# A change to a kernel

A Trainium2 kernel in raw Bass. Each change is traced through the code before it is run; then its result is given, and at the end why.

## The inputs

From the reference program:

~~~python
D_MODEL = 1024
BATCH = 1
SEQ = 256
DEPTH = 2
D_FF = 2816
CHUNK = 128
A_GROUPS = 8
A_GROUP_DIM = 128
A_WIDTH = A_GROUPS * A_GROUP_DIM
B_HEAD_DIM = 64
B_WIDTH = D_MODEL
B_HEADS = B_WIDTH // B_HEAD_DIM
DECAY_LORA = 64
AAA_LORA = 64
MV_LORA = 32
GATE_WIDTH = 2 * D_MODEL
SHIFT_WIDTH_FIRST = 3 * B_WIDTH + DECAY_LORA + AAA_LORA
SHIFT_WIDTH_REST = SHIFT_WIDTH_FIRST + MV_LORA
IN_WIDTH_FIRST = GATE_WIDTH + 2 * A_WIDTH + SHIFT_WIDTH_FIRST
IN_WIDTH_REST = GATE_WIDTH + 2 * A_WIDTH + SHIFT_WIDTH_REST
NORM_EPS = 1e-6
LN_EPS = 1e-5
GN_EPS = 64e-5
_first_inputs = first_inputs
_narrow_inputs = first_inputs
GRID_W = 64
CTX_LEN = 256
N_MIXERS = 3
HEAD_DIM = 64
ROPE_BASE = 10000.0
ROPE_PAIRS_PER_AXIS = HEAD_DIM // 4
Q_BLOCK = 128
NEG_INF = -1e30
DIFF_HEADS = D_MODEL // (2 * HEAD_DIM)
NA_HEADS = D_MODEL // HEAD_DIM
NA_KH_MAX = 8
NA_KW = 16
SWA_HEADS = D_MODEL // HEAD_DIM
SWA_KV_HEADS = SWA_HEADS // 4
SWA_WINDOW = 128
CONV_W = 3
def setup_inputs(seed=0):
    out = dict(first_inputs(seed))
    for name, value in second_inputs(seed + 1).items():
        if name != "x":
            out[name + "_2"] = value
    return out
def setup_inputs(seed=0):
    import zlib
    import numpy as np
    out = dict(_drawn_inputs(seed))
    spreads = {}
    factors = {'ada_b_2': 2.918,
     'norm_mix_2': 5.543,
     'ffn_conv_b_2': 7.887,
     'a_subln_2': 5.155,
     'b_rpb_2': 4.207}
    for name, (base, spread) in spreads.items():
        noise = np.random.default_rng([zlib.crc32(name.encode()), seed]).standard_normal(out[name].shape)
        drawn = base * np.exp(spread * noise) if base else spread * noise
        out[name] = __import__('jax').numpy.asarray(drawn.astype(out[name].dtype))
    for name, factor in factors.items():
        out[name] = (out[name] * factor).astype(out[name].dtype)
    return out
~~~

## The kernel

This version passes the check below. Parts that the changes do not touch are left out, as marked.

~~~python
from contextlib import ExitStack, contextmanager
import numpy as np
import concourse.bass as bass
from concourse import mybir
F32 = mybir.dt.float32
F32R = mybir.dt.float32r
ACT = mybir.ActivationFunctionType
ALU = mybir.AluOpType
AX = mybir.AxisListType
P = 128
D = 1024
T = 256
NT = T // P
# ... lines 14 to 16 left out
LORA = 64
MV = 32
CHUNK = 64
HEADS = 16
HD = 64
# ... lines 22 to 32 left out
C_PAIR_T = C_LEVEL + 5 * CHUNK
C_ID64 = C_PAIR_T + CHUNK
C_CHUNK = C_ID64 + CHUNK
C_SEL = C_CHUNK + 2
NCONST = C_SEL + 8
def constants():
    a = np.arange(P)
    row, col = a[:, None], a[None, :]
    same = row // CHUNK == col // CHUNK
    i, j = a[:, None] % CHUNK, np.arange(CHUNK)[None, :]
# ... lines 43 to 49 left out
    for n in range(6):
        m = (i >> (n + 1) == j >> (n + 1)) & (i >> n & 1 == 1) & (j >> n & 1 == 0)
        if n:
            out[:, C_LEVEL + CHUNK * (n - 1):C_LEVEL + CHUNK * n] = m | (i == j)
    out[:, C_PAIR_T:C_PAIR_T + CHUNK] = ((j >> 1 == i >> 1) & (j & 1 == 1) & (i & 1 == 0)) | (i == j)
    out[:, C_ID64:C_ID64 + CHUNK] = i == j
    for c in range(2):
        out[:, C_CHUNK + c] = (a // CHUNK == c) * np.float32(-DECAY)
# ... lines 58 to 63 left out
    ar = (t // 64).astype(np.float32)[:, None] * inv
# ... lines 65 to 81 left out
    plan, at = {}, 0
# ... lines 83 to 101 left out
def projections(l):
    parts = (Q_PART, K_PART, V_PART)
    streams = ((0, parts), (1, (K_PART, V_PART))) if l else ((1, parts), (0, parts))
    return [(s, part, half) for s, which in streams for part in which for half in range(2)]
def turned_after(l):
    order = projections(l)
    out = [[] for _ in order]
    for j, (s, part, half) in enumerate(order):
        if part != V_PART:
            out[j + 1].append((s, part, (2 * half, 2 * half + 1)))
# ... lines 112 to 116 left out
    def next(self, view, k=1):
        if self.i is None:
            self.base[view] = self.base.get(view, 0) + k
            return self.base[view]
        self.local[view] = self.local.get(view, 0) + k
        return self.i * self.per[view] + (self.base.get(view, 0) + self.local[view])
# ... lines 123 to 131 left out
def build(nc, wstream, wada, vecs, cols, consts, x_in, ctx_in, mus, lora_wa, lora_v, wst, convw, cc, lam,
          toe, rope, window, out, mod_scr, vfirst_scr):
    ctx = ExitStack()
    with ctx:
        top = nc.sbuf_base
        base = (top + 63) // 64 * 64
        place = {"at": base}
        def sb(name, shape, dt=F32, at=None):
            size = 4 * int(np.prod(shape[1:]))
            if at is None:
                at = place["at"]
                place["at"] += (size + 31) // 32 * 32
# ... lines 144 to 146 left out
        ring = place["at"]
# ... lines 148 to 150 left out
        X = sb("X", [P, NT, D])
# ... lines 152 to 164 left out
        arena = place["at"]
        KB = 1024
        def ar(name, kib, shape, dt=F32):
            return sb(name, shape, dt, at=arena + int(kib * KB))
# ... lines 169 to 174 left out
        R, K, V = ar("R", 0, [P, NT, D]), ar("K", 8, [P, NT, D]), ar("V", 16, [P, NT, D])
        KK, AA = ar("KK", 24, [P, NT, D]), ar("AA", 32, [P, NT, D])
# ... lines 177 to 181 left out
        PREV = ar("PREV", 85, [P, 2, NT, 512])
        DIF = ar("DIF", 40, [P, NT, 512])
        VF = ar("VF", 72, [P, NT, D])
        ADAS = ar("ADAS", 89, [P, 2, 512])
        A0, EX = ar("A0", 60, [P, D]), ar("EX", 56, [P, 2, D])
        GTT = ar("GTT", 77, [CHUNK, P])
        CC_IN, CC = ar("CC_IN", 93, [P, 2 * KT]), ar("CC", 93.5, [P, 2 * KT])
# ... lines 189 to 196 stand in the diff
        SQ = ar("SQ", 56, [P, NT, D])
        XC = ar("XC", 0, [P, NT, D])
        QTX, QTC = ar("QTX", 8, [P, KT, T]), ar("QTC", 16, [P, KT, T])
        KTT = ar("KTT", 24, [P, KT, 2 * T])
        VV = ar("VV", 40, [P, 4, D])
        PR = ar("PR", 76, [P, 2, 2, 512])
        AT = ar("AT", 84, [P, 2, 512])
# ... lines 204 to 212 left out
        DIAG = ar("DIAG", 60, [P, NT, P])
        RB_X, DIAG_X = ar("RB_X", 8, [P, T]), ar("DIAG_X", 9, [P, NT, P])
        XN_C = ar("XN_C", 8, [P, NT, D])
        OUTS = (XN, XN_C)
        US = ar("US", 52, [P, 2, NT, 512])
        CV = ar("CV", 76, [P, 2, 4, T])
        HV = ar("HV", 84, [P, 2, 2, T])
        CW = ar("CW", 88, [P, 4, 2 * FT])
        ACC = [ctx.enter_context(nc.psum_tensor(f"ACC{i}", [P, NT, 512], F32)) for i in range(2)]
        TP = [ctx.enter_context(nc.psum_tensor(f"TP{i}", [P, 512], F32)) for i in range(2)]
        M = [ctx.enter_context(nc.psum_tensor(f"M{i}", [P, 512], F32)) for i in range(2)]
        A4 = [ACC[0][:, 0, :], ACC[0][:, 1, :], ACC[1][:, 0, :], ACC[1][:, 1, :]]
        MOD_BANK = (TP[0], A4[0], A4[1])
        names = ["land0", "land1", "ada_land0", "ada_land1", "ada_land2", "ada_land3",
                 "ada_land4", "ada_land5", "ada_land6", "ada_land7", "ada_used", "ada_copied", "ada_sum", "gt_ready", "gt_copied", "bc0", "bc1", "a0_land", "hi_ready", "lo_ready",
                 "unit_done", "acc_ready", "acc_free0", "acc_free1", "tp_ready", "tp_free0", "tp_free1",
                 "tf_ready", "hi_feat", "feat_ready", "xn_ready", "ss_ready", "rs_ready", "sil_ready",
                 "hid_ready", "bc_free", "phase_done", "p_ready", "mix_done", "shift0", "shift1", "zero_ready",
                 "mu_land", "lora_tanh", "lora_tr", "pre_ready", "sig_ready", "vsig_ready", "asig_ready",
                 "gn_done", "r_done", "bonus_ready", "merge_done", "res_ready", "x_half", "diag_ready", "norm_ready",
# ... lines 233 to 239 stand in the diff
                 "o_ready", "o_copied", "o_free", "sc_free", "bias0", "bias1", "bias2", "bias_ready",
                 "bias_free", "win_land", "u_copy", "cv_ready", "cv_conv", "sg_ready", "hv_ready", "out_ready",
                 "out_land", "half_ready"]
        sem = {n: ctx.enter_context(nc.semaphore(n)) for n in names}
        block = ctx.enter_context(nc.Block())
        def row(v):
            return vecs[v:v + 1, :].broadcast_to([P, D])
        def whole(t):
            return t[:, :, :].rearrange("p t n -> p (t n)")
        def heads(t):
            return t[:, :, :].rearrange("p t (h d) -> p (t h) d", d=HD)
        def shifted(l, n):
            if n == 0:
                return LOR[:, :, 0:SHIFT[l] - 3 * D], SHIFT[l] - 3 * D, 3 * D
            half = (n - 1) % 2
            return (R, K, V)[(n - 1) // 2][:, :, 512 * half:512 * half + 512], 512, 512 * (n - 1)
# ... lines 256 to 261 stand in the diff
        ROOT_AT, SCALE_AT, TURN_AT = 17, 18, 20
        def ident(n=P):
            return K_[0:n, C_ID:C_ID + n]
        def diag_of(s, first):
            return DIAG_X if first and s == 0 else DIAG
        def rates_of(s, first):
            return RB_X[:, :] if first and s == 0 else RB[:, s, :]
# ... lines 269 to 301 left out
        def _(pe):
# ... lines 303 to 307 left out
            def mm(*a, **k):
                return pe.matmul(*a, skip_group_check=True, **k)
            def unit_wide(h_hi, h_lo, part, width=512, tiles=NT, mid=None):
                pe.wait_ge(sem["lo_ready"], c.next("lo_ready"))
                s, acc = st["u"] % SPLIT, ACC[st["b"] % 2]
                for k in range(4):
                    if k == 2 and part == 0 and mid:
                        mid()
                    cols_ = slice(512 * k, 512 * k + width)
                    for t in range(tiles):
                        a = h_hi[:, 4 * part + k, P * t:P * t + P]
                        al = h_lo[:, 4 * part + k, P * t:P * t + P]
                        mm(acc[:, t, 0:width], a, w_hi[:, s, cols_], start=part == 0 and k == 0, stop=False)
                        mm(acc[:, t, 0:width], a, w_lo[:, s, cols_], start=False, stop=False)
                        last = mm(acc[:, t, 0:width], al, w_hi[:, s, cols_], start=False, stop=part == 1 and k == 3)
# ... lines 323 to 333 left out
            def down_part(j, k, n):
                s = (st["u"] + j) % SPLIT
                acc = ACC[(st["b"] + n) % 2]
                cols_ = slice(1024 * k + 512 * n, 1024 * k + 512 * n + 512)
                for t in range(NT):
                    a, al = (z[:, 2 * j + k, P * t:P * t + P] for z in (FT_hi, FT_lo))
                    first, end = j == 0 and k == 0, j == FT // 2 - 1 and k == 1
                    mm(acc[:, t, :], a, w_hi[:, s, cols_], start=first, stop=False)
                    mm(acc[:, t, :], a, w_lo[:, s, cols_], start=False, stop=False)
                    last = mm(acc[:, t, :], al, w_hi[:, s, cols_], start=False, stop=end)
# ... lines 344 to 369 left out
            def turn(src, n, dst=None, k0=0):
                pe.wait_ge(sem[f"tp_free{st['tp'] % 2}"], c.next(f"tp_free{st['tp'] % 2}"))
                bank = TP[st["tp"] % 2]
                for k in range(n):
                    for t in range(NT):
                        last = pe.transpose(bank[:, (NT * k + t) * P:(NT * k + t + 1) * P],
# ... lines 376 to 394 left out
            def row_rates(s, first=False):
                pe.wait_ge(sem["diag_ready"], c.next("diag_ready"))
                for t in range(NT):
                    last = mm(M[s][:, P * t:P * t + P], K_[:, C_ONE:C_ONE + P], diag_of(s, first)[:, t, :],
# ... lines 399 to 426 left out
            def mixer(l):
# ... lines 428 to 432 left out
                bank = TP[st["tp"] % 2]
                for t in range(NT):
                    last = pe.transpose(bank[:, P * t:P * t + P], LOR[:, t, 0:P], ident())
                if l:
                    for t in range(NT):
                        last = pe.transpose(bank[0:MV, T + P * t:T + P * t + P], LOR[:, t, P:P + MV], ident())
# ... lines 439 to 444 left out
                def up(w, part):
                    for t in range(NT):
                        pe.wait_ge(sem[f"acc_free{st['b'] % 2}"], c.next(f"acc_free{st['b'] % 2}"))
                        for n in range(2):
                            last = mm(ACC[st["b"] % 2][:, n, :], LORT[:, part, P * t:P * t + P],
# ... lines 450 to 452 left out
                def sums(t, tri):
# ... lines 454 to 456 left out
                    for n in range(2):
                        last = mm(ACC[st["b"] % 2][:, n, :], K_[:, tri:tri + P], T1[:, t, 512 * n:512 * n + 512],
# ... lines 459 to 469 left out
                sums(0, C_TRIX)
                sums(0, C_TRI)
                mod_units(l, 4, 6)
                sums(1, C_TRIX)
                for t in range(NT):
                    for q in range(KT):
                        last = mm(M[0][:, 4 * q + 2 * t:4 * q + 2 * t + 2], T1[:, t, P * q:P * q + P],
# ... lines 477 to 479 left out
                sums(1, C_TRI)
# ... lines 481 to 487 left out
                if l:
                    pe.transpose(M[0][0:CHUNK, 0:P], GT[:, :, :, :, :].rearrange("p l w s k -> p (l w s k)"),
# ... lines 490 to 492 left out
                features(R, "r_done")
                pe.wait_ge(sem["va_ready"], c.next("va_ready"))
                for t in range(NT):
                    pe.wait_ge(sem[f"acc_free{st['b'] % 2}"], c.next(f"acc_free{st['b'] % 2}"))
                    for g in range(8):
                        last = mm(ACC[st["b"] % 2][:, g // 4, P * (g % 4):P * (g % 4) + P], WST[:, g, :],
# ... lines 499 to 512 left out
            def mod_units(l, a, b):
                for n in range(a, b):
                    group, k = divmod(n, 8)
                    bank = MOD_BANK[group]
                    pe.wait_ge(sem[f"ada_land{n % ADA_SLOTS}"], c.next(f"ada_land{n % ADA_SLOTS}", 16))
                    for j in range(4):
                        last = mm(bank[32 * j:32 * j + 32, :], CB[:, k, :],
                                  ADW[:, ada_slot(l, n), 512 * j:512 * j + 512], start=k == 0, stop=k == 7)
# ... lines 521 to 527 stand in the diff
                              K_[:, C_SEL:C_SEL + 8], start=True, stop=True)
                last.then_inc(sem["ada_sum"], 1)
            def wkv_parallel(l, g, t):
                for p in range(4):
                    if p >= 2:
                        pe.wait_ge(sem["abt_ready"], c.next("abt_ready"))
                    for n, src in enumerate((KK, R, AA, K)):
                        last = pe.transpose(TP[p % 2][:, P * n:P * n + P],
                                            src[:, t, P * (4 * g + p):P * (4 * g + p) + P], ident())
                    last.then_inc(sem["turned_ready"], 1)
                for pair in range(2):
# ... lines 539 to 541 left out
                    for p in (2 * pair, 2 * pair + 1):
                        for b in range(2):
                            at = 256 * (p % 2) + P * b
                            for tok in CHUNKS:
                                for hb, of in enumerate(CHUNKS):
                                    last = mm(M[hb][tok, at:at + P].rearrange("p (a n) -> p a n", a=2),
                                              ABT[of, p, 2 + b, tok], ABT[of, p, 0:2, tok], start=True, stop=True)
# ... lines 549 to 556 left out
                for h in range(2):
                    pe.wait_ge(sem["xt_ready"], c.next("xt_ready"))
                    for n in range(4):
                        for tok in CHUNKS:
                            last = mm(TP[h][tok, CHUNK * n:CHUNK * n + CHUNK], XX[tok, 4 * h + n, 1, :],
                                      K_[tok, C_ID64:C_ID64 + CHUNK], start=True, stop=True)
                    last.then_inc(sem["u_ready"], 1)
# ... lines 564 to 572 stand in the diff
                        for n in range(4):
                            for tok in CHUNKS:
# ... lines 575 to 590 stand in the diff
                for ch, rows in enumerate(CHUNKS):
                    if t == 0 and ch == 0:
# ... lines 593 to 620 stand in the diff
                pe.wait_ge(sem["s_done"], c.next("s_done"))
            def project(l):
                turned = turned_after(l)
                for j, (s, _, _) in enumerate(projections(l)):
                    if j == 6:
                        need_features()
                    block_wide(*((HB_hi, HB_lo) if s else (HA_hi, HA_lo)), fresh=j == 0)
# ... lines 628 to 633 left out
            def scores(n, s, q, hp):
                keys = slice(T, 2 * T) if s else slice(0, 2 * T)
                for hb in range(2):
                    rows = slice(HD * hb, HD * hb + HD)
                    pe.wait_ge(sem["sc_free"], c.next("sc_free"))
                    mm(A4[2 * (n % 2) + hb][:, 0:keys.stop - keys.start], (QTC if s else QTX)[rows, hp, P * q:P * q + P],
                       KTT[rows, hp, keys], start=True, stop=True).then_inc(sem["sc_ready"], 1)
            def turn_probs(n, s, heads_):
                nk = 2 if s else 4
                pe.wait_ge(sem["mix_ready"], c.next("mix_ready"))
                for hb in range(heads_):
                    pe.wait_ge(sem[f"tp_free{st['tp'] % 2}"], c.next(f"tp_free{st['tp'] % 2}"))
                    for k in range(nk):
                        last = pe.transpose(TP[st["tp"] % 2][:, P * k:P * k + P],
# ... lines 648 to 650 left out
            def values(n, s, hp, heads_):
                nk, w = 2 if s else 4, P // heads_
                pe.wait_ge(sem["o_free"], c.next("o_free"))
                for hb in range(heads_):
                    pe.wait_ge(sem["at_ready"], c.next("at_ready"))
                    for k in range(nk):
                        kt = k if s == 0 else 2 + k
                        last = mm(M[n % 2][:, w * hb:w * hb + w], AT[:, st["at"] % 2, P * k:P * k + P],
# ... lines 659 to 700 left out
            def conv_ffn(l, s):
# ... lines 702 to 715 left out
                if l == 0:
                    other = X if s else XC
                    next(d), next(d)
                    normed_half(other, 1 - s, 0)
                    next(d), next(d)
                    normed_half(other, 1 - s, 1)
# ... lines 722 to 740 left out
        class Side:
# ... lines 742 to 755 left out
            def pair(self):
                self.b += 1
                return ACC[(self.b - 1) % 2]
            def bank(self):
                self.tp += 1
                return TP[(self.tp - 1) % 2]
# ... lines 762 to 772 left out
        def tile(b, h, k, dyn):
            at = FT * h + 2 * b + k
            return slice(at, at + 1) if dyn is None else bass.ds(dyn * 4 + at, 1)
        @block.scalar
        def _(act):
# ... lines 778 to 782 left out
            def split(n):
                for _ in range(min(n, NUNITS - e.u)):
# ... lines 785 to 788 left out
                    act.activation(w_hi[:, s, :], unit, ACT.Copy).then_inc(sem["hi_ready"], 1)
# ... lines 790 to 800 left out
            def raw_features(late=1):
                e.skip_turns(4)
                for g in range(KT // 2):
# ... lines 804 to 806 left out
                    act.activation(HA_hi[:, 2 * g:2 * g + 2, :].rearrange("p k n -> p (k n)"), TF[:, g % 2, :],
                                   ACT.Copy).then_inc(sem["hi_feat"], 1)
# ... lines 809 to 831 left out
            def feature_hi(dst, gain=None):
                act.wait_ge(sem["tp_ready"], c.next("tp_ready"))
                bank = e.bank()[:, :].rearrange("p (k n) -> p k n", n=T)
                if gain is None:
                    act.activation(dst, bank, ACT.Copy).then_inc(sem["hi_feat"], 1)
                else:
                    act.activation(dst, bank, ACT.Identity, scale=gain).then_inc(sem["hi_feat"], 1)
# ... lines 839 to 881 left out
            def mod_copy(l, group):
                act.wait_ge(sem["ada_used"], ADA_UNITS * l + 8 * group + 8)
                act.activation(ADAS[:, group % 2, :], MOD_BANK[group][:, :], ACT.Copy).then_inc(sem["ada_copied"], 1)
            def wkv(l, n):
                for p in range(4):
                    act.wait_ge(sem["turned_ready"], c.next("turned_ready"))
                    act.activation(ABT[:, p, :, :].rearrange("p a n -> p (a n)"), TP[p % 2][:, :], ACT.Copy) \
# ... lines 889 to 891 left out
                for h in range(2):
                    act.wait_ge(sem["u_ready"], c.next("u_ready"))
                    act.activation(XX[:, 4 * h:4 * h + 4, 0, :], TP[h][:, 0:256].rearrange("p (n x) -> p n x", n=4),
                                   ACT.Copy).then_inc(sem["x_ready"], 1)
                for j in range(1, 6):
                    for h in range(2):
                        act.wait_ge(sem["u_ready"], c.next("u_ready"))
                        if j < 5:
# ... lines 900 to 906 stand in the diff
                        act.wait_ge(sem["ada_used"], ADA_UNITS * l + 16 + 4 * (n - 2) + 2 * (j - 1))
# ... lines 908 to 917 stand in the diff
                w = SHIFT[l] - 3 * D
                evacuate(LOR[:, :, 0:w], "p_ready", width=w)
                evacuate(cols(R, 0), "p_ready")
                if l == 0:
                    act.wait_ge(sem["lam_ready"], c.next("lam_ready"))
                    act.activation(ST[:, 20:22], ST[:, 18:20], ACT.Exp).then_inc(sem["lam_exp"], 1)
# ... lines 924 to 926 left out
                    act.activation(CB[:, :, :].rearrange("p k (s n) -> p k s n", s=2),
                                   CC[:, :].rearrange("p (k s) -> p k s", s=2).unsqueeze(3).broadcast_to([P, KT, 2, 16]),
                                   ACT.Copy).then_inc(sem["cc_ready"], 1)
                evacuate(cols(R, 1), "p_ready")
# ... lines 931 to 935 left out
                bank = e.bank()
                for part in range(2):
                    rows = slice(LORA * part, LORA * part + LORA)
                    last = act.activation(LORT[rows, part, :], bank[rows, 0:T], ACT.Copy)
                if l:
                    last = act.activation(LORT[0:MV, 2, :], bank[0:MV, T:2 * T], ACT.Copy)
# ... lines 942 to 944 left out
                evacuate(cols(V, 0), "p_ready", ahead=0)
                evacuate(cols(V, 1), "p_ready", ahead=0)
                root(32)
                act.wait_ge(sem["mix_done"], 7 * l + 6)
                for src, name in ([(AA, "vsig_ready")] if l else []) + [(T1, "sig_ready"), (AA, "asig_ready")]:
# ... lines 950 to 967 left out
                act.activation(GAM[:, :], M[0][:, 0:32], ACT.Exp)
# ... lines 969 to 1000 left out
            def project(l):
# ... lines 1002 to 1009 left out
                for j, (s, part, half) in enumerate(projections(l)):
                    if part == V_PART:
                        act.wait_ge(sem["unit_done"], e.reached())
                        acc = e.pair()
                        act.activation(VV[:, 2 * s:2 * s + 2, 512 * half:512 * half + 512], acc[:, :, :], ACT.Copy)
                        act.drain().then_inc(e.acc_free(), 1)
                    elif s:
                        act.wait_ge(sem["unit_done"], e.reached())
                        acc = e.pair()
                        act.activation(cols(XN, half), acc[:, :, :], ACT.Copy)
# ... lines 1020 to 1028 left out
            def take_turned(s, part, groups):
                for g in groups:
                    act.wait_ge(sem["tp_ready"], c.next("tp_ready"))
                    bank = e.bank()
                    dst = (QTC if s else QTX)[:, 2 * g:2 * g + 2, :] if part == Q_PART else \
                        KTT[:, 2 * g:2 * g + 2, T * s:T * s + T]
                    act.activation(dst, bank[:, :].rearrange("p (k n) -> p k n", n=T), ACT.Copy)
# ... lines 1036 to 1043 left out
            def turned_probs(n, nk, at):
                act.wait_ge(sem["tp_ready"], c.next("tp_ready"))
                bank = e.bank()
                act.activation(AT[:, at % 2, 0:nk * P], bank[:, 0:nk * P], ACT.Copy).then_inc(sem["at_ready"], 1)
                act.drain().then_inc(e.tp_free(), 1)
            def exps(n, nk, biased):
                st0 = 8 * (n % 2)
                for hb in range(2):
                    if biased or hb == 0:
                        act.wait_ge(sem["max_ready"], c.next("max_ready"))
                    src = SC[:, n % 2, hb, :] if biased else A4[2 * (n % 2) + hb][:, 0:nk * P]
# ... lines 1055 to 1092 left out
            def attend():
                def outputs(n):
                    q, hp = n // 8, n % 8
                    act.wait_ge(sem["o_ready"], c.next("o_ready"))
                    for hb in range(2):
                        k = 32 + 2 * (n % 4) + hb
                        act.activation(XN[:, q, P * hp + HD * hb:P * hp + HD * hb + HD], M[n % 2][:, HD * hb:HD * hb + HD],
# ... lines 1100 to 1116 left out
            def conv_ffn(l, s):
# ... lines 1118 to 1124 left out
                def up(b):
                    act.wait_ge(sem["unit_done"], e.reached())
                    acc = e.pair()
                    act.activation(US[:, b % 2, :, :], acc[:, :, :], ACT.Copy).then_inc(sem["u_copy"], 1)
                    act.drain().then_inc(e.acc_free(), 1)
                def conv(b, dyn=None):
                    for h in range(2):
                        act.wait_ge(sem["tp_ready"], c.next("tp_ready"))
                        bank = e.bank()
                        for k in range(2):
                            col = tile(b, h, k, dyn)
                            last = act.activation(CV[:, b % 2, 2 * h + k, :], bank[:, T * k:T * k + T], ACT.Identity,
# ... lines 1137 to 1142 left out
                def hidden(b, dst):
                    act.wait_ge(sem["hv_ready"], c.next("hv_ready"))
                    act.activation(dst, HV[:, b % 2, :, :], ACT.Copy).then_inc(sem["hi_feat"], 1)
# ... lines 1146 to 1189 left out
        def _(dve):
# ... lines 1191 to 1223 left out
            def feature_lo(dst, dst_hi, gain=None):
                c.next("tp_ready")
                dve.wait_ge(sem["hi_feat"], c.next("hi_feat"))
                bank = e.bank()[:, :].rearrange("p (k n) -> p k n", n=T)
                if gain is None:
                    tt(dst, bank, dst_hi.bitcast(F32), ALU.subtract).then_inc(sem["feat_ready"], 1)
                else:
                    stt(dst, bank, gain, dst_hi.bitcast(F32), ALU.mult, ALU.subtract).then_inc(sem["feat_ready"], 1)
# ... lines 1232 to 1236 left out
            def features_scaled(hi, lo, scaled, rest, groups=range(KT // 2)):
# ... lines 1238 to 1240 left out
                for g in groups:
                    dve.wait_ge(sem["tp_ready"], c.next("tp_ready"))
                    bank = e.bank()
                    for k in range(2):
                        last = scaled(TF[:, g % 2, T * k:T * k + T], bank[:, T * k:T * k + T], 2 * g + k)
# ... lines 1246 to 1322 left out
            def prepare(l):
# ... lines 1324 to 1330 left out
                if l:
                    add_rows(AA, vector())
# ... lines 1333 to 1337 left out
                if l:
                    dve.wait_ge(sem["vf_land"], c.next("vf_land", 16))
                    dve.wait_ge(sem["vsig_ready"], c.next("vsig_ready", 2))
                    tt(whole(VF), whole(VF), whole(V), ALU.subtract)
                    dve.drain()
                    tt(whole(VF), whole(VF), whole(AA), ALU.mult)
                    dve.drain()
                    tt(whole(V), whole(V), whole(VF), ALU.add)
                dve.wait_ge(sem["a0_land"], c.next("a0_land", 16))
                add_rows(AA, A0[:, :])
                v = vector()
                dve.wait_ge(sem["asig_ready"], c.next("asig_ready", 2))
                stt(T2[:, :, :], AA[:, :, :], -1.0, both(v), ALU.add, ALU.mult)
# ... lines 1351 to 1356 left out
                tt(T2[:, :, :], R[:, :, :], both(v), ALU.mult)
                dve.drain().then_inc(sem["bc_free"], 1)
                tt(whole(AA), whole(AA), whole(KK), ALU.mult)
# ... lines 1360 to 1369 left out
                for t in range(NT):
# ... lines 1371 to 1373 left out
                    last = tt(R[:, t, :], R[:, t, :], w, ALU.mult)
# ... lines 1375 to 1377 left out
                    tt(AA[:, t, :], AA[:, t, :], w, ALU.mult)
# ... lines 1379 to 1381 left out
            def unit_keys():
                v = vector()
                tt(KK[:, :, :], K[:, :, :], both(v), ALU.mult)
                dve.drain().then_inc(sem["bc_free"], 1)
                tt(whole(AA), whole(KK), whole(KK), ALU.mult)
                dve.drain()
                dve.tensor_reduce(SS[:, :], heads(AA), AX.X, ALU.add)
                dve.drain()
                rates(32, floor=1e-24)
            def mask(col, n, width=P):
# ... lines 1392 to 1398 stand in the diff
                    bias = COL[:, at:at + 8].rearrange("p (a f) -> p f a", f=4).unsqueeze(3).broadcast_to([P, 4, 2, 2])
                    if m in (2, 5):
                        dst = GT[:, l, m // 3, :, :].rearrange("p s (a f) -> p f a s", f=4)
                    else:
                        dst = MODC[:, l, (0, 1, None, 2, 3)[m], :, :].rearrange("p (a f) s -> p f a s", f=4)
                    tt(dst, sums[:, :, 2 * (m % 2):2 * (m % 2) + 2, :], bias, ALU.add)
                dve.drain()
                if group != 1:
                    w = group // 2
# ... lines 1408 to 1410 left out
            def wkv(g, t):
                if t == 0:
                    dve.drain()
                    dve.memset(S[:, :, :], 0.0)
                    dve.drain().then_inc(sem["s_zero"], 1)
                for h in range(2):
                    dve.wait_ge(sem["gram_ready"], c.next("gram_ready"))
                    for hb in range(2):
                        last = tt(LG[:, 4 * h + hb:4 * h + 4:2, :], M[hb][:, :].rearrange("p (a n) -> p a n", a=2),
# ... lines 1420 to 1422 left out
                    low = LG[:, 4 * h:4 * h + 4, 0:CHUNK]
                    tt(low, low, mask(C_ID64, 4, CHUNK), ALU.add)
                    dve.drain()
                    tt(XX[:, 4 * h:4 * h + 4, 1, :], low, mask(C_PAIR_T, 4, CHUNK), ALU.mult).then_inc(sem["xt_ready"], 1)
                for j in range(5):
                    for h in range(2):
                        dve.wait_ge(sem["t_ready"], c.next("t_ready"))
                        tt(TM[:, 4 * h:4 * h + 4, :], TP[h][:, 0:256].rearrange("p (n x) -> p n x", n=4),
                           mask(C_LEVEL + CHUNK * j, 4, CHUNK), ALU.mult).then_inc(sem["tm_ready"], 1)
                    if g and j in (2, 3):
                        split(1)
# ... lines 1434 to 1449 stand in the diff
                split(2)
            def group_norm():
                dve.tensor_reduce(SS[:, :], heads(R), AX.X, ALU.add)
                dve.drain()
                ts(RS[:, :], SS[:, :], -1.0 / HD, None, ALU.mult)
                dve.drain()
                tt(heads(R), heads(R), per_head(RS[:, :], 32, HD), ALU.add)
                dve.drain()
                tt(whole(T1), whole(R), whole(R), ALU.mult)
# ... lines 1459 to 1464 left out
                tt(heads(R), heads(R), per_head(RS[:, :], 32, HD), ALU.mult)
                v = vector()
                dve.drain()
                tt(R[:, :, :], R[:, :, :], both(v), ALU.mult)
# ... lines 1469 to 1471 left out
                tt(R[:, :, :], R[:, :, :], both(v), ALU.add)
                dve.drain().then_inc(sem["bc_free"], 1)
                dve.wait_ge(sem["bonus_ready"], c.next("bonus_ready"))
                tt(whole(R), whole(R), whole(SQ), ALU.add)
                dve.drain().then_inc(sem["gn_done"], 1)
                dve.drain().then_inc(sem["r_done"], 1)
            def mixer(l):
# ... lines 1479 to 1511 left out
                if l:
                    dve.wait_ge(sem["gt_ready"], c.next("gt_ready"))
                    dve.tensor_copy(GTT[:, :], M[0][0:CHUNK, 0:P]).then_inc(sem["gt_copied"], 1)
# ... lines 1515 to 1586 left out
            def modulated_part(l, w, s, groups):
                rb = rates_of(s, l == 0 and w == 0)
                if 0 in groups:
                    dve.wait_ge(sem["rb_ready"], c.next("rb_ready"))
                    dve.tensor_copy(rb, M[s][:, 0:T])
# ... lines 1592 to 1620 left out
            def project(l):
# ... lines 1622 to 1627 left out
                for j, (s, part, half) in enumerate(projections(l)):
                    if s or part == V_PART:
                        e.skip(2, 1)
                    else:
# ... lines 1632 to 1635 left out
                        if l == 0:
                            rotate(acc, half)
                        else:
                            dve.tensor_copy(cols(XN, half), acc[:, :, :])
# ... lines 1640 to 1645 left out
            def attend_pair():
                def peak(n):
                    st0, w = 8 * (n % 2), T if PAIR_TURNS[n][0] else 2 * T
                    dve.wait_ge(sem["sc_ready"], c.next("sc_ready", 2))
                    dve.tensor_reduce(ST[:, st0:st0 + 2], ACC[n % 2][:, :, 0:w], AX.X, ALU.max)
# ... lines 1651 to 1663 left out
                def output(n):
                    (s, q, hp), k = PAIR_TURNS[n], 32 + 2 * (n % 4)
                    dve.wait_ge(sem["o_ready"], c.next("o_ready"))
                    ts(OUTS[s][:, q, P * hp:P * hp + P], M[n % 2][:, 0:P], ST[:, k:k + 1], None, ALU.mult) \
# ... lines 1668 to 1715 left out
            def attend():
                def peak(n):
                    st0 = 8 * (n % 2)
                    for hb in range(2):
                        dve.wait_ge(sem["sc_ready"], c.next("sc_ready"))
                        src = A4[2 * (n % 2) + hb]
# ... lines 1722 to 1766 left out
            def conv_ffn(l, s, src):
# ... lines 1768 to 1772 left out
                def conv(b, dyn=None):
                    for h in range(2):
                        c.next("tp_ready")
                        dve.wait_ge(sem["cv_ready"], c.next("cv_ready"))
                        bank = e.bank()
                        for k in range(2):
                            col = tile(b, h, k, dyn)
                            y, u = CV[:, b % 2, 2 * h + k, :], bank[:, T * k:T * k + T]
                            stt(y[:, 1:T], u[:, 0:T - 1], CW[:, 0, col], y[:, 1:T], ALU.mult, ALU.add)
                        dve.drain()
                        for k in range(2):
                            col = tile(b, h, k, dyn)
                            y, u = CV[:, b % 2, 2 * h + k, :], bank[:, T * k:T * k + T]
# ... lines 1786 to 1860 left out
        def _(pool):
# ... lines 1862 to 1882 left out
            def mixer(l):
# ... lines 1884 to 1906 left out
                if not l:
                    pool.wait_ge(sem["v_final"], c.next("v_final"))
                    pool.dma_start(vfirst_scr, V[:, :, :]).then_inc(sem["v_stored"], 16)
# ... lines 1910 to 1916 left out
                pool.tensor_tensor(heads(SQ), heads(V), BN[:, :, :].rearrange("p t h -> p (t h)").unsqueeze(2)
# ... lines 1918 to 2002 left out
def kernel(**inputs):
# ... lines 2004 to 2008 left out
    for l in range(2):
        for n, name in enumerate(("rwkv_w0", "rwkv_a0", "rwkv_k_k", "rwkv_k_a", "rwkv_r_k", "rwkv_gn_g", "rwkv_gn_b",
                                  "sgu_ln_g", "sgu_ln_b")):
            vecs[10 * l + n] = i[name][l].reshape(-1)
        for at, name in ((G_FFN1, "ffn1_norm"), (G_MIX, "mix_norm"), (G_FFN2, "ffn2_norm"), (G_NMIX, "norm_mix_2"),
                         (G_NFFN, "norm_ffn_2")):
# ... lines 2015 to 2049 left out
~~~

## The check

Each version is built for the chip and then run in the instruction-level simulator with its race detector on. The run must end, and the outputs must be finite and agree with the reference within bounds. A version can fail by a data race, a semaphore race, a deadlock, NaN or inf, wrong values, a read of memory that it has not written, or a refusal by the build. The simulator fills memory that was never written with NaN and refuses most reads of bytes that still belong to an earlier tile. The race detector takes semaphore waits and drains, with what follows from them, as order. Queue order serves between TensorE's matmuls and transposes, except in the row-tile case below; on another engine it does not order a compute instruction's write after an earlier compute instruction's read, whatever the distance. It also counts as data races, when nothing orders them, two engines on one PSUM bank and 32-partition quadrant, reads included; two matmuls from different row tiles of one tiling mode into one bank and quadrant; and two Pool instructions in which different Q7 cores both read or both write the same 16 partitions, the cores being counted from each operand's start partition. A wait on an engine's compute instruction covers its earlier compute instructions. Most reads of SBUF or PSUM bytes last written under another tensor's name are refused, padding included.

## Change 1, to the kernel above

~~~diff
--- before.py
+++ after.py
@@ -189,8 +189,8 @@
         ABT = ar("ABT", 64, [P, 4, 4, P])
         LG = ar("LG", 72, [P, 8, 256])
         XX, TM = ar("XX", 40, [P, 8, 2, CHUNK]), ar("TM", 44, [P, 8, CHUNK])
-        PM, U = ar("PM", 46, [P, 8, CHUNK]), ar("U", 48, [P, 8, CHUNK])
-        S, SG, ST_NEW = ar("S", 50, [P, 4, P]), ar("SG", 52, [P, 4, CHUNK]), ar("ST_NEW", 53, [P, 4, CHUNK])
+        PM, U = ar("PM", 46, [P, 2, 4, CHUNK]), ar("U", 48, [P, 2, 4, CHUNK])
+        S, SG, ST_NEW = (ar(n, at, [P, 4, CHUNK]) for n, at in (("S", 50), ("SG", 52), ("ST_NEW", 53)))
         VA, UA = ar("VA", 8, [P, NT, D]), ar("UA", 16, [P, NT, D])
         MERG, GATE_A, GATE_B = (ar(n, at, [P, NT, D]) for n, at in (("MERG", 24), ("GATE_A", 32), ("GATE_B", 40)))
         WST = ar("WST", 48, [P, 8, P])
@@ -233,7 +233,7 @@
                  "rb_ready", "rs_pre", "v_final", "cw_land", "rope_land", "exp_ready",
                  "exp_used", "param_land", "v_stored", "vf_land", "gam_ready", "turned_ready", "abt_ready",
                  "gram_ready", "lg_ready", "xt_ready", "t_ready", "tm_ready", "u_ready", "x_ready", "pp_ready",
-                 "pm_ready", "uu_ready", "u_copied", "s_ready", "y_ready", "s_done", "y_done",
+                 "pm_even", "pm_odd", "uu_ready", "u_copied", "s_ready", "y_ready", "s_done", "y_done",
                  "s_zero", "wst_land", "va_ready", "gelu_ready", "gate_ready", "const_land", "x_land",
                  "ctx_land", "cc_land", "cc_ready", "mod_stored", "lam_ready", "lam_exp",
                  "lam_land", "q_ready", "sc_ready", "max_ready", "prob_ready", "mix_ready", "at_ready",
@@ -256,6 +256,12 @@
         def arrival(u):
             return raw[:, u % RAW, :], f"land{u % RAW}"
         CHUNKS = (slice(0, CHUNK), slice(CHUNK, 2 * CHUNK))
+        def side(ch, n):
+            return CHUNKS[ch ^ n % 2]
+        def place(a, n):
+            return slice(256 * a + CHUNK * (n // 2), 256 * a + CHUNK * (n // 2) + CHUNK)
+        def four(t):
+            return t.rearrange("p (n x) -> p n x", x=CHUNK)
         def head(g, n):
             return slice(512 * g + HD * n, 512 * g + HD * n + HD)
         PAIR_TURNS = [(s, q, hp) for s in range(2) for q in range(NT) for hp in range(8)]
@@ -521,7 +527,7 @@
                     last.then_inc(sem["ada_used"], 1)
             def mod_sums(l, group):
                 pe.wait_ge(sem["ada_copied"], 3 * l + group + 1)
-                bank = M[1] if group == 0 else A4[2]
+                bank = M[1] if group == 0 else MOD_BANK[group]
                 for f in range(4):
                     at = 32 * group + 8 * f
                     last = mm(bank[:, at:at + 8], ADAS[:, group % 2, P * f:P * f + P],
@@ -564,9 +570,9 @@
                 pe.wait_ge(sem["lg_ready"], c.next("lg_ready"))
                 for a in range(2):
                     for n in range(8):
-                        for tok in CHUNKS:
-                            mm(M[a][tok, CHUNK * n:CHUNK * n + CHUNK], LG[tok, n, P + CHUNK * a:P + CHUNK * a + CHUNK],
-                               V[tok, t, head(g, n)], start=n == 0, stop=False)
+                        for ch, tok in enumerate(CHUNKS):
+                            mm(M[n % 2][side(ch, n), place(a, n)], LG[tok, n, P + CHUNK * a:P + CHUNK * a + CHUNK],
+                               V[tok, t, head(g, n)], start=a == 0 and n < 2, stop=False)
                 for j in range(1, 6):
                     for h in range(2):
                         pe.wait_ge(sem["x_ready"], c.next("x_ready"))
@@ -575,16 +581,23 @@
                                 last = mm(TP[h][tok, CHUNK * n:CHUNK * n + CHUNK], LG[tok, 4 * h + n, 0:CHUNK],
                                           XX[tok, 4 * h + n, 0, :], start=True, stop=True)
                         last.then_inc(sem["t_ready"], 1)
+                    if j == 5:
+                        pe.wait_ge(sem["tm_ready"], c.next("tm_ready", 2))
+                        for par in range(2):
+                            for n in range(par, 8, 2):
+                                for ch, tok in enumerate(CHUNKS):
+                                    last = mm(TP[par][side(ch, n), place(0, n)], TM[tok, n, :], XX[tok, n, 1, :],
+                                              start=True, stop=True)
+                            last.then_inc(sem["u_ready"], 1)
+                        break
                     for h in range(2):
                         pe.wait_ge(sem["tm_ready"], c.next("tm_ready"))
                         for n in range(4):
                             xt, tm = XX[:, 4 * h + n, 1, :], TM[:, 4 * h + n, :]
-                            if j < 5:
-                                for tok in CHUNKS:
-                                    mm(TP[h][tok, P * n:P * n + CHUNK], xt[tok], tm[tok], start=True, stop=True)
-                            at = P * n + CHUNK if j < 5 else CHUNK * n
                             for tok in CHUNKS:
-                                last = mm(TP[h][tok, at:at + CHUNK], tm[tok], xt[tok], start=True, stop=True)
+                                mm(TP[h][tok, P * n:P * n + CHUNK], xt[tok], tm[tok], start=True, stop=True)
+                            for tok in CHUNKS:
+                                last = mm(TP[h][tok, P * n + CHUNK:P * n + P], tm[tok], xt[tok], start=True, stop=True)
                         last.then_inc(sem["u_ready"], 1)
                 pe.wait_ge(sem["x_ready"], c.next("x_ready", 2))
             def wkv_chain(g, t):
@@ -593,28 +606,34 @@
                         pe.wait_ge(sem["s_zero"], c.next("s_zero"))
                     if ch:
                         pe.wait_ge(sem["s_done"], c.next("s_done"))
-                    for p in range(4):
-                        last = mm(M[0][rows, P * p:P * p + P], ABT[:, p, 0, rows], S[:, p, :], start=False, stop=True)
+                    for n in range(8):
+                        of = CHUNKS[n % 2]
+                        last = mm(M[n % 2][side(ch, n), place(0, n)], ABT[of, n // 2, 0, rows], S[of, n // 2, :],
+                                  start=False, stop=True)
                     last.then_inc(sem["pp_ready"], 1)
-                    for p in range(4):
-                        mm(M[1][rows, P * p:P * p + P], ABT[:, p, 1, rows], S[:, p, :], start=False, stop=False)
+                    for n in range(8):
+                        of = CHUNKS[n % 2]
+                        mm(M[n % 2][side(ch, n), place(1, n)], ABT[of, n // 2, 1, rows], S[of, n // 2, :],
+                           start=False, stop=False)
                     for n in range(8):
                         p, of = n // 2, CHUNKS[n % 2]
                         mm(TP[ch][of, CHUNK * p:CHUNK * p + CHUNK], K[rows, t, head(g, n)], V[rows, t, head(g, n)],
                            start=p == 0, stop=False)
-                    pe.wait_ge(sem["pm_ready"], c.next("pm_ready"))
+                    pe.wait_ge(sem["pm_even"], c.next("pm_even"))
+                    pe.wait_ge(sem["pm_odd"], c.next("pm_odd"))
                     for n in range(8):
-                        last = mm(M[0][rows, CHUNK * n:CHUNK * n + CHUNK], XX[rows, n, 1, :], PM[rows, n, :],
+                        half = side(ch, n)
+                        last = mm(ACC[1][rows, n % 2, place(0, n)], XX[half, n, 1, :], PM[half, n % 2, n // 2, :],
                                   start=True, stop=True)
                     last.then_inc(sem["uu_ready"], 1)
                     pe.wait_ge(sem["u_copied"], c.next("u_copied"))
                     for n in range(8):
                         p, of = n // 2, CHUNKS[n % 2]
-                        last = mm(TP[ch][of, CHUNK * p:CHUNK * p + CHUNK], AA[rows, t, head(g, n)], U[rows, n, :],
+                        last = mm(TP[ch][of, CHUNK * p:CHUNK * p + CHUNK], AA[rows, t, head(g, n)], U[rows, n % 2, p, :],
                                   start=False, stop=True)
                     last.then_inc(sem["s_ready"], 1)
                     for n in range(8):
-                        last = mm(M[1][rows, CHUNK * n:CHUNK * n + CHUNK], LG[rows, n, CHUNK:P], U[rows, n, :],
+                        last = mm(M[n % 2][side(ch, n), place(1, n)], LG[rows, n, CHUNK:P], U[rows, n % 2, n // 2, :],
                                   start=False, stop=True)
                     last.then_inc(sem["y_ready"], 1)
                 pe.wait_ge(sem["y_done"], c.next("y_done", 2))
@@ -900,7 +919,7 @@
                             act.activation(XX[:, 4 * h:4 * h + 4, :, :].rearrange("p n a x -> p (n a x)"), TP[h][:, :],
                                            ACT.Copy).then_inc(sem["x_ready"], 1)
                         else:
-                            act.activation(XX[:, 4 * h:4 * h + 4, 1, :],
+                            act.activation(XX[:, h:8:2, 1, :],
                                            TP[h][:, 0:256].rearrange("p (n x) -> p n x", n=4),
                                            ACT.Copy).then_inc(sem["x_ready"], 1)
                     if n >= 2 and j in (2, 3):
@@ -908,10 +927,9 @@
                         split(1)
                 for rows in CHUNKS:
                     act.wait_ge(sem["pp_ready"], c.next("pp_ready"))
-                    act.activation(PM[rows, :, :].rearrange("p n x -> p (n x)"), M[0][rows, :], ACT.Copy) \
-                        .then_inc(sem["pm_ready"], 1)
+                    act.activation(PM[rows, 0, :, :], four(M[0][rows, 0:256]), ACT.Copy).then_inc(sem["pm_even"], 1)
                     act.wait_ge(sem["uu_ready"], c.next("uu_ready"))
-                    act.activation(U[rows, :, :].rearrange("p n x -> p (n x)"), M[0][rows, :], ACT.Copy) \
+                    act.activation(U[rows, :, :, :].rearrange("p a n x -> p a (n x)"), ACC[1][rows, :, 0:256], ACT.Copy) \
                         .then_inc(sem["u_copied"], 1)
             def mixer(l):
                 raw_features()
@@ -1392,7 +1410,7 @@
                 return K_[:, col:col + width].unsqueeze(1).broadcast_to([P, n, width])
             def mod_columns(l, group):
                 dve.wait_ge(sem["ada_sum"], 3 * l + group + 1)
-                sums = (M[1] if group == 0 else A4[2])[:, 32 * group:32 * group + 32] \
+                sums = (M[1] if group == 0 else MOD_BANK[group])[:, 32 * group:32 * group + 32] \
                     .rearrange("p (f j s) -> p f j s", f=4, j=4)
                 for m in (2 * group, 2 * group + 1):
                     at = G_ADA + 48 * l + 8 * m
@@ -1434,16 +1452,18 @@
                 for ch, rows in enumerate(CHUNKS):
                     at = 16 * g + 2 * t + ch
                     gam = GAM[:, at:at + 13:4].unsqueeze(2).broadcast_to([P, 4, CHUNK])
-                    for of in CHUNKS:
-                        tt(SG[of, :, :], S[of, :, of], gam[of], ALU.mult)
+                    other = CHUNKS[1 - ch]
+                    dve.wait_ge(sem["pp_ready"], c.next("pp_ready"))
+                    dve.tensor_copy(PM[other, 1, :, :], four(M[1][other, 0:256])).then_inc(sem["pm_odd"], 1)
+                    tt(SG[:, :, :], S[:, :, :], gam, ALU.mult)
                     dve.wait_ge(sem["s_ready"], c.next("s_ready"))
-                    tt(ST_NEW[:, :, :], TP[ch][:, 0:256].rearrange("p (n x) -> p n x", n=4), gam, ALU.mult)
+                    tt(ST_NEW[:, :, :], four(TP[ch][:, 0:256]), gam, ALU.mult)
                     dve.drain()
-                    for of in CHUNKS:
-                        last = tt(S[of, :, of], ST_NEW[of, :, :], SG[of, :, :], ALU.add)
-                    last.then_inc(sem["s_done"], 1)
+                    tt(S[:, :, :], ST_NEW[:, :, :], SG[:, :, :], ALU.add).then_inc(sem["s_done"], 1)
                     dve.wait_ge(sem["y_ready"], c.next("y_ready"))
-                    dve.tensor_copy(R[rows, t, 512 * g:512 * g + 512], M[1][rows, :]).then_inc(sem["y_done"], 1)
+                    y = four(R[:, t, 512 * g:512 * g + 512])
+                    dve.tensor_copy(y[rows, 0:8:2, :], four(M[0][rows, 256:512]))
+                    dve.tensor_copy(y[rows, 1:8:2, :], four(M[1][other, 256:512])).then_inc(sem["y_done"], 1)
                     dve.drain()
             def pass_block():
                 e.skip(2, 1)
~~~

### Trace

1. The hunks in order.
   - Tensors: PM and U become `[P, 2, 4, CHUNK]` at 46 and 48 KiB. S shrinks to `[P, 4, CHUNK]`.
   - Semaphores: `pm_ready` is replaced by `pm_even` and `pm_odd`.
   - Helpers: `side`, `place` and `four` are added inside `build`.
   - `mod_sums` and `mod_columns`: `A4[2]` becomes `MOD_BANK[group]`, so A4[0] or A4[1].
   - `wkv_parallel`: the LG·V products are laid out by head parity in M[0] and M[1], and round j = 5 writes TP by parity.
   - `wkv_chain`: per-head products go into M[n % 2], and the solve goes into ACC[1].
   - ScalarE: XX is taken with step 2, PM even comes from M[0], and U comes from ACC[1].
   - VectorE: a new `pp_ready` wait, PM odd from M[1], full-width S updates, and two y copies.

2. SBUF. PM and U are 2·4·64·4 = 2048 bytes each, covering 46–48 and 48–50 KiB. S is 1024 bytes at 50, SG is at 52 and ST_NEW at 53. None overlap. `dve.memset(S[:, :, :], 0.0)` covers the whole smaller S before any read of it.

3. Name question: does `def place(a, n)` break `place = {"at": base}`, which `sb` reads? `sb` reads the dictionary only under `if at is None`, and every printed `sb` or `ar` call stands before the new definition. The printed lines show no later use.

4. Modulation banks. Group 1 sums go into A4[0] after `pe.wait_ge(sem["ada_copied"], ...)`, so ScalarE's read of that bank is over before PE overwrites it. VectorE reads the same bank after `ada_sum`. Group 2 accumulates in A4[1], a different bank. The call sites of `mod_columns` are left out, so its distance from the next use of ACC[0] cannot be fixed.

5. LG·V in `wkv_parallel`. With `side(ch, n) = CHUNKS[ch ^ n % 2]`, head 0 puts chunk 0 in M[0] partitions 0–63 and chunk 1 in 64–127. Head 1 puts chunk 0 in M[1] partitions 64–127 and chunk 1 in 0–63.
   - `start=a == 0 and n < 2` is true once per bank and half, on the first matmul there. That clears the bits of all 2 KiB for those quadrants.
   - Heads 2 to 7 and a = 1 use disjoint columns 256a + 64(n // 2), so their bits are clear and they overwrite. The last, n = 7 with a = 1, lands at 448–511.
   - Each bank half gets a single row tile in this loop.

6. Round j = 5. PE waits `c.next("tm_ready", 2)`, so VectorE has read both TP banks before they are overwritten. TP[1] halves change row tile from tok → tok to ch → 1 − ch. The same wait separates them, because TM was computed from the t_ready matmuls. Counts: four rounds of 2 plus 2 give 10 `tm_ready`, against 5·2 increments. `u_ready` still gets 2 in this round. ScalarE's first copy writes even heads of XX while PE's second half reads odd heads, so they do not meet.

7. Row tiles in the chain. At ch = 1, even heads contract over partitions 0–63 into M[0] partitions 64–127, where LG·V came from 64–127. Two row tiles therefore write one bank and quadrant. The closing `pe.wait_ge(sem["x_ready"], c.next("x_ready", 2))` lies between them. It depends on ScalarE copies that waited on PE increments issued after LG·V, and matmuls complete in program order, so these are ordered.

8. ACC[1] question: the chain writes it with no `acc_free` wait, so is an old reader still live? PE has by then waited on `x_ready` from ScalarE and `tm_ready` from VectorE, issued after the earlier evacuations on both engines. Within the chain, bank 0 takes row tile ch and bank 1 takes row tile 1 − ch into `rows`, one each. ScalarE's U copy is closed by `u_copied`.

9. PM handover in the chain, at (g, t) = (0, 0), ch = 0. PE issues eight matmuls into `M[n % 2][side(ch, n), place(0, n)]`. These go to M[0] partitions 0–63 columns 0–255 and M[1] partitions 64–127 columns 0–255. Then comes `last.then_inc(sem["pp_ready"], 1)`.
   - ScalarE wakes and runs `act.activation(PM[rows, 0, :, :], four(M[0][rows, 0:256]), ACT.Copy)`, reading M[0] partitions 0–63.
   - VectorE wakes and runs `dve.tensor_copy(PM[other, 1, :, :], four(M[1][other, 0:256]))`, reading M[1] partitions 64–127.
   - What does PE do meanwhile? The next eight instructions are `mm(M[n % 2][side(ch, n), place(1, n)], ABT[of, n // 2, 1, rows], S[of, n // 2, :], start=False, stop=False)`. Head 0 writes M[0] partitions 0–63 columns 256–319, and head 1 writes M[1] partitions 64–127 columns 256–319.

10. Is anything between them? PE's next wait is `pe.wait_ge(sem["pm_even"], ...)`, which stands after these eight matmuls and the eight K·V matmuls into TP[ch]. Neither reader waits on anything later than `pp_ready`. So PE's write and the reads are unordered on the same bank and the same quadrants. Columns 0–255 and 256–511 of a 512-column fp32 tensor are the same 2 KiB bank. The Trainium skill's PSUM page states that TensorE writing one bank × quadrant while ScalarE or VectorE reads it collides even at disjoint columns. In the earlier layout, the a = 0 products sat in M[0] and the a = 1 products in M[1], so ScalarE's read of M[0] met no write there. The new parity layout puts both halves in each bank.

11. ch = 1 repeats it with halves swapped: ScalarE reads M[0] 64–127 while PE writes 64–127 at columns 256–511. It recurs in every (g, t).

12. The remaining places. In the y copies, VectorE reads M[0][rows] and M[1][other] after `y_ready`. PE's ch = 1 products write the opposite halves of each bank, so these are apart. The last chunk is covered by `c.next("y_done", 2)`. S is rewritten only after `s_ready`, later than PE's a = 1 reads of S, and `dve.drain()` stands before that write. By index the values agree: in the solve PM and XX are both read at `side(ch, n)`, PM with n // 2 and XX with n.

13. Weighing. Values, counts and space hold on the printed lines. The M[0] and M[1] conflict after `pp_ready` needs no special schedule to be unordered, and it is met in the first chunk of the first block. The forecast is a data race of the bank-conflict kind.

Verdict before the run: it fails with a data race (chance of passing: 4 in 100).

### Result

The version failed with a data race.

~~~text
PsumBankConflict: PSUM bank conflict (core 0): DVE READ(M1) and the earlier PE WRITE(M1) both use PSUM bank 7, partitions 64-95, and nothing orders them: the earlier instruction is PE instruction #1626 and engine DVE is only synchronized with PE instructions through #1618.
Prior Instruction I-1700 :  PE Matmult out=[dt.float32@M1_set+33216:[[512, 64], [1, 64]]] in=[dt.float32@S_102_set+16576:[[256, 64], [1, 64]], dt.float32@ABT_96_set+132736:[[2048, 64], [1, 64]]] start_tensor_calc=False stop_tensor_calc=False tile_size=(64, 64) tile_position=(64, 64) 
Current Instruction I-16513 : DVE TensorCopy wait:S[pp_ready]>=1 out=[dt.float32@PM_100_set+33024:[[512, 64], [1, 256]]] in=[dt.float32@M1_set+32768:[[512, 64], [1, 256]]]  update:S[pm_odd]++1
~~~

## Trying a fix

Steps 9 to 11 found this: the DVE copy into PM reads M1 columns 0–255 after `pp_ready` (PE #1618), while PE #1626, an `ABT[of, n // 2, 1, rows]` product, writes partitions 64–95. Those products must follow `pm_even` and `pm_odd`; K·V can stay ahead.

~~~diff
--- before.py
+++ after.py
@@ -613,8 +613,4 @@
                     last.then_inc(sem["pp_ready"], 1)
                     for n in range(8):
-                        of = CHUNKS[n % 2]
-                        mm(M[n % 2][side(ch, n), place(1, n)], ABT[of, n // 2, 1, rows], S[of, n // 2, :],
-                           start=False, stop=False)
-                    for n in range(8):
                         p, of = n // 2, CHUNKS[n % 2]
                         mm(TP[ch][of, CHUNK * p:CHUNK * p + CHUNK], K[rows, t, head(g, n)], V[rows, t, head(g, n)],
@@ -622,4 +618,8 @@
                     pe.wait_ge(sem["pm_even"], c.next("pm_even"))
                     pe.wait_ge(sem["pm_odd"], c.next("pm_odd"))
+                    for n in range(8):
+                        of = CHUNKS[n % 2]
+                        mm(M[n % 2][side(ch, n), place(1, n)], ABT[of, n // 2, 1, rows], S[of, n // 2, :],
+                           start=False, stop=False)
                     for n in range(8):
                         half = side(ch, n)
~~~

Both PM copies end before the eight products write M[0] and M[1], in either chunk. K·V goes only to TP[ch], so nothing writes the banks being read. S is still read before `uu_ready`, hence before VectorE rewrites it, and `u_copied` still separates the products from LG·U in another row tile. No count or address changes. The remaining risk is a second fault hidden behind this one, chiefly in ACC[1] or the left-out callers. Chance of passing: 86 in 100.

The patched version passed the check.

The run confirms the reordering in the simulator; the patched version was not run on a chip. The patch cures the fault: the second products now follow both readers of their banks, and the parity layout stays whole. It gives up the overlap of those eight products with the PM copies; K·V keeps its own. No hunk was tested alone.

## Why change 1 failed

The rule, from the check and the Trainium skill's PSUM page: two engines must not use one bank and quadrant at once, even in disjoint columns. Before the change, ScalarE read M[0] while PE wrote M[1].

On a chip these can overlap; the PSUM page gives `PSUM_COLLISION`, status 1004 and wrong reads (this kernel on a chip: not run).

The trace in hindsight. The forecast was right. Steps 9 and 10 decided it, and they hold: both readers are released by `pp_ready`, and no wait stands before PE's next eight matmuls. Step 9 names head 1; the message catches the last odd head, n = 7, of the same run. Step 13's "first chunk of the first block" agrees with `S[pp_ready]>=1`. Step 8 rested partly on left-out evacuation lines, and step 4 left the `mod_columns` call sites open. The failing run does not settle those; the patched version keeps the `MOD_BANK[group]` sums and the solve in ACC[1], and it passed. The trace named no second fault, and none showed.

To carry over. When a relayout puts two product groups into one PSUM bank, check that no engine reads one group after a semaphore while TensorE, past that increment and with no wait for the reader, writes the other in the same quadrants.
